# A change to a kernel

A Trainium2 kernel in raw Bass. Each change is traced through the code before it is run; then its result is given, and at the end why.

## The inputs

From the reference program:

~~~python
D_MODEL = 1024
BATCH = 1
SEQ = 512
DEPTH = 2
ROPE_THETA = 10000.0
QBLOCK = 128
NORM_EPS = 1e-6
NEG_INF = -1e30
MLA_HEADS = 8
MLA_Q_LORA = 384
MLA_KV_LORA = 256
MLA_NOPE = 64
MLA_ROPE = 32
MLA_V = 64
SWA_HEADS = 8
SWA_KV_HEADS = 2
SWA_HD = 64
SWA_WINDOW = 128
DIFF_HEADS = 4
DIFF_HD = 64
FOX_HEADS = 8
FOX_HD = 64
FORGET_BIAS_MEAN = 3.0
EVEN_WIDTH = MLA_HEADS * MLA_V + SWA_HEADS * SWA_HD
ODD_WIDTH = DIFF_HEADS * 2 * DIFF_HD + FOX_HEADS * FOX_HD
EVEN_SPLITS = [MLA_Q_LORA, MLA_KV_LORA, MLA_ROPE, SWA_HEADS * SWA_HD,
               SWA_KV_HEADS * SWA_HD, SWA_KV_HEADS * SWA_HD, EVEN_WIDTH]
ODD_SPLITS = [DIFF_HEADS * 2 * DIFF_HD, DIFF_HEADS * 2 * DIFF_HD, DIFF_HEADS * 2 * DIFF_HD,
              FOX_HEADS * FOX_HD, FOX_HEADS * FOX_HD, FOX_HEADS * FOX_HD, FOX_HEADS, ODD_WIDTH]
EVEN_IN = sum(EVEN_SPLITS)
ODD_IN = sum(ODD_SPLITS)
N_MIXERS = 2
CONV_WIDTH = 31
HGRN_HEADS = 8
HGRN_DK = D_MODEL // HGRN_HEADS
CHUNK = 64
D_FF = 4 * D_MODEL
def setup_inputs(seed=0):
    out = dict(first_inputs(seed))
    for name, value in second_inputs(seed + 1).items():
        if name != "x":
            out[name + "_2"] = value
    return out
def setup_inputs(seed=0):
    import zlib
    import numpy as np
    out = dict(_drawn_inputs(seed))
    spreads = {}
    factors = {'b_ada': 2.865,
     'g_pre': 4.902,
     'g_post': 6.233,
     'ev_q_norm': 8.0,
     'ev_kv_norm': 8.0,
     'ev_sinks': 8.0,
     'od_subln': 34.402,
     'norm1_g_2': 4.009,
     'ada_b_2': 2.728,
     'conv_dw_b_2': 21.962,
     'conv_ln_g_2': 5.139,
     'conv_ln_b_2': 43.147,
     'hgrn_lb_logits_2': 8.0,
     'hgrn_gn_g_2': 6.204,
     'norm2_g_2': 4.842}
    for name, (base, spread) in spreads.items():
        noise = np.random.default_rng([zlib.crc32(name.encode()), seed]).standard_normal(out[name].shape)
        drawn = base * np.exp(spread * noise) if base else spread * noise
        out[name] = __import__('jax').numpy.asarray(drawn.astype(out[name].dtype))
    for name, factor in factors.items():
        out[name] = (out[name] * factor).astype(out[name].dtype)
    return out
~~~

## The kernel

This version passes the check below. Parts that the changes do not touch are left out, as marked.

~~~python
import itertools
import numpy as np
import concourse.bass as bass
from concourse import mybir
from contextlib import ExitStack
F32, F32R, BF16, U8 = mybir.dt.float32, mybir.dt.float32r, mybir.dt.bfloat16, mybir.dt.uint8
ALU, ACT, AX = mybir.AluOpType, mybir.ActivationFunctionType, mybir.AxisListType
P, S, D = 128, 512, 1024
C = D // P
NT = S // P
RING = 4
RAW_RING = 3
AHEAD = RING - 1
ADA_RING = 2
ADA_FIRST = 16
# ... lines 16 to 18 left out
TAPS = 31
PAD = TAPS // 2
FF_GROUP = 8
def columns(parts):
    at, where = 0, {}
    for name, n in parts:
        where[name] = (at, n)
        at += n
    return where, at
VECTORS, NV = columns([
# ... lines 29 to 35 stand in the diff
def shape_tables():
    t = np.zeros((P, NTAB), np.float32)
    def put(name, a):
        at, n = TABLES[name]
        t[:a.shape[0], at:at + n] = a
    put("ident", np.eye(P, dtype=np.float32))
    put("ones", np.ones((P, P), np.float32))
    p64 = np.zeros((P, P), np.float32)
# ... lines 44 to 74 left out
def chunked(v):
    v = np.asarray(v).reshape(-1, P)
    return v.T
def pack_vectors(I):
    v = np.zeros((P, NV), np.float32)
    def put(name, a):
        at, n = VECTORS[name]
        v[:a.shape[0], at:at + n] = a
    for l in (0, 1):
        put(f"b_ada{l}", chunked(I["b_ada"][l])); put(f"ada_b{l}", chunked(I["ada_b_2"][l]))
    put("g_pre", chunked(I["g_pre"])); put("g_post", chunked(I["g_post"]))
    put("q_norm", chunked(I["ev_q_norm"])); put("kv_norm", chunked(I["ev_kv_norm"]))
    put("sinks", np.broadcast_to(I["ev_sinks"].reshape(1, 8), (P, 8)))
    put("forget", I["od_forget_bias"].reshape(8, 1))
    put("lam", np.broadcast_to(I["od_lambda"].reshape(1, 256), (P, 256)))
    put("subln", chunked(I["od_subln"]))
    put("norm1", chunked(I["norm1_g_2"])); put("norm2", chunked(I["norm2_g_2"]))
    put("dw_w", I["conv_dw_w_2"][0].reshape(TAPS, 8, P).transpose(2, 1, 0).reshape(P, 8 * TAPS))
# ... lines 93 to 98 stand in the diff
    return w[:, col:col + m].reshape(k, P, m).transpose(1, 0, 2).reshape(P, k * m)
def weight_tiles(I):
    ev, od, hg, ci = I["ev_w_in"][0], I["od_w_in"][0], I["hgrn_w_in_2"][0], I["conv_w_in_2"][0]
    out = []
    out += [tile_of(ev, c) for c in (0, 128, 256, 384, 512, 576)]
    out += [tile_of(ev, 672 + 128 * j) for j in (4, 5, 0, 1, 2, 3)]
    out += [tile_of(ev, 1440 + 128 * j) for j in (4, 5, 6, 7, 0, 1, 2, 3)]
    out += [tile_of(I["ev_w_uq"][0], 96 * h, 96) for h in range(8)]
# ... lines 107 to 115 left out
    for l in (0, 1):
# ... lines 117 to 120 left out
        else:
            for h in range(8):
                out += [tile_of(hg, 1024 * part + 128 * h) for part in range(5)]
            out += [tile_of(I["hgrn_w_out_2"][0], 128 * j) for j in range(8)]
        for g in range(4):
            out += [tile_of(I["mlp_w1_2"][l], 1024 * g + 128 * j) for j in range(8)]
            out += [tile_of(I["mlp_w2_2"][l][1024 * g:1024 * (g + 1)], 128 * j) for j in range(8)]
    full = np.zeros((len(out), P, D), np.float32)
    for n, t in enumerate(out):
        full[n, :, :t.shape[1]] = t
    return full
# ... lines 132 to 137 stand in the diff
    return np.ascontiguousarray(np.broadcast_to(np.stack([I["c"][0], I["c_2"][0]])[None], (P, 2, D)))
N_TILES = 20 + 16 + 16 + 33 + 8 + 24 + 64 + 48 + 64
N_ADA = 144
PARTITION_END = 229344
class Signal:
    def __init__(self, sem):
        self.sem, self.total = sem, 0
    def take(self, n):
        m = Mark(self.sem, self.total)
        self.total += n
        return m
class Mark:
    def __init__(self, sem, base):
        self.sem, self.base = sem, base
    def at(self, k, less=0):
        return k + (self.base - less)
def build(nc, x_in, vec_in, tab_in, mask_in, w_in, ada_in, cond_in, out):
    ctx = ExitStack()
    with ctx:
        sems = {}
        free_places = {"a_split": 2, "glu": 2}
        def signal(name):
            if name not in sems:
                sems[name] = Signal(ctx.enter_context(nc.semaphore(name)))
                sems[name].total = free_places.get(name, 0)
            return sems[name]
        def sb(name, shape, dt=F32):
            return ctx.enter_context(nc.sbuf_tensor(name, shape, dt))
        XT = sb("xT", [P, C, S])
        hh_at = (nc.sbuf_base + 31) // 32 * 32
        hl_at = hh_at + 4 * C * S
        HH, HL = sb("h_hi", [P, C, S], F32R), sb("h_lo", [P, C, S], F32R)
        assert nc.sbuf_base == hl_at + 4 * C * S
        RAW = sb("w_raw", [P, RAW_RING, D])
        WH, WL = sb("w_hi", [P, RING, D], F32R), sb("w_lo", [P, RING, D], F32R)
# ... lines 173 to 175 left out
        MOD, MODRAW = sb("mod", [P, N_ADA]), sb("mod_sums", [P, N_ADA])
        COND = sb("cond", [P, D])
        GAIN = sb("gains", [P, 64])
# ... lines 179 to 184 left out
        def view(kb, shape, size=None):
            n = int(np.prod(shape))
            a = AR[:, int(kb * 256):int(kb * 256) + n]
            if len(shape) == 1:
                return a
            names = "abcd"[:len(shape)]
            return a.rearrange(f"p ({' '.join(names)}) -> p {' '.join(names)}", **{names[i]: shape[i] for i in range(len(shape))})
        def place_at(name, offset, shape, dt=F32):
            return nc.alloc_sbuf_tensor_at(name, shape, dt, offset=offset)
        bank = [ctx.enter_context(nc.psum_tensor(f"bank{i}", [P, S], F32)) for i in range(8)]
        def vec(name, i=0, n=1):
            at, _ = VECTORS[name]
            return VEC[:, at + i:at + i + n]
# ... lines 198 to 204 left out
        first_ada = [ctx.enter_context(nc.semaphore(f"first_ada{i}")) for i in range(ADA_FIRST // 2)]
        cond_in_sbuf = ctx.enter_context(nc.semaphore("cond_in_sbuf"))
        x_here = Mark(ctx.enter_context(nc.semaphore("x_here")), 0)
        ones_here = Mark(ctx.enter_context(nc.semaphore("ones_here")), 0)
        vectors_in = ctx.enter_context(nc.semaphore("vectors_in"))
# ... lines 210 to 214 left out
        ada_summed = ctx.enter_context(nc.semaphore("ada_summed"))
        out_sent = ctx.enter_context(nc.semaphore("out_sent"))
        class Own:
            def __init__(self, name):
                self.sem, self.n = ctx.enter_context(nc.semaphore(name)), 0
# ... lines 220 to 234 left out
        def after(mark, k):
            return Mark(mark.sem, mark.base + k)
        next_tile = [0]
        tile_width = []
        bank_read = {}
# ... lines 240 to 243 left out
        def ada_next(tiles):
            places = {}
            for t in tiles:
                if ada_given[0] < N_ADA:
                    places[t] = (ada_given[0],)
                    ada_given[0] += 1
            return places
        class Stage:
            steps = 1
            def pe(self, e): pass
            def act(self, e): pass
            def dve(self, e): pass
            def pool(self, e): pass
            def pe_step(self, e, i): self.pe(e)
            def act_step(self, e, i): self.act(e)
# ... lines 259 to 266 stand in the diff
                self.lo = lo if callable(lo) else lambda k: lo[:, k, :]
                next_tile[0] += count
                tile_width.extend([K * M] * count)
                if isinstance(chunks, Mark):
                    chunks = [after(chunks, k) for k in range(K)]
                self.dve_work, self.chunks = dve_work, chunks
                self.ready, self.evac, self.who = ready, evac, evac_engine
                self.free = signal("evacuated_" + evac_engine).take(count)
                self.banks, self.before = [banks[t % len(banks)] for t in range(count)], []
                for t, b in enumerate(self.banks):
                    self.before.append(bank_read.get(b))
                    bank_read[b] = (self.free.sem, self.free.at(t + 1))
            def matmuls(self, t, ks):
                slot, o = (self.n0 + t) % RING, bank[self.banks[t]][0:self.M, :]
                for k in ks:
                    cols = slice(k * self.M, (k + 1) * self.M)
                    nc.tensor.matmul(o, WH[:, slot, cols], self.hi(k), start=(k == 0), stop=False)
                    nc.tensor.matmul(o, WH[:, slot, cols], self.lo(k), start=False, stop=False)
                    last = nc.tensor.matmul(o, WL[:, slot, cols], self.hi(k), start=False, stop=(k == self.K - 1))
                return last
            def place_of(self, i):
                t, p = i // self.parts, i % self.parts
# ... lines 289 to 294 stand in the diff
                            free_bank(pe, self.before[t])
                        if t == 0 and self.chunks[k]:
                            pe.wait_ge(self.chunks[k].sem, self.chunks[k].at(1))
                        last = self.matmuls(t, (k,))
                        if k == self.K - 1:
                            last.then_inc(tile_done, 1)
            def pe_step(self, pe, i):
                t, p = self.place_of(i)
# ... lines 303 to 313 left out
                for k in range(p * self.K // self.parts, (p + 1) * self.K // self.parts):
                    if self.chunks and t == 0 and self.chunks[k]:
                        pe.wait_ge(self.chunks[k].sem, self.chunks[k].at(1))
                    last = self.matmuls(t, (k,))
                if p == self.parts - 1:
                    last.then_inc(tile_done, 1)
# ... lines 320 to 334 left out
            def dve_step(self, dve, i):
                t, p = self.place_of(i)
                for t in range(self.outer) if i == 0 else (t,):
                    self.dve_tile(dve, t, p)
# ... lines 339 to 351 left out
        class Interleaved(Project):
            def pe_part(self, pe, t, part):
                n = self.n0 + t
                if part == 0:
                    pe.wait_ge(*lower_half(n))
                    free_bank(pe, self.before[t])
                last = self.matmuls(t, range(part * self.K // 4, (part + 1) * self.K // 4))
                if part == 3:
                    last.then_inc(tile_done, 1)
            def act_part(self, act, t):
                n = self.n0 + t
                self.evacuate(act, t)
                split_hi(act, n + AHEAD)
            def dve_part(self, dve, t):
                split_lo(dve, self.n0 + t + AHEAD)
        def plain_evac(dst, at, func=ACT.Copy, rows=slice(0, P)):
            place = dst if callable(dst) else lambda k: dst[:, k, :]
            def evac(eng, b, t, j, half, free):
# ... lines 370 to 399 stand in the diff
        class ModBias(Stage):
            def __init__(self, first, end):
                self.first, self.end, self.read = first, end, signal("mod_ready").take(1)
            def dve(self, dve):
                dve.wait_ge(ada_summed, self.end)
                n = self.end - self.first
                nc.vector.tensor_tensor(MOD[:, self.first:self.end], MODRAW[:, self.first:self.end], vec("b_ada0", self.first, n), ALU.add).then_inc(self.read.sem, 1)
                dve.wait_ge(self.read.sem, self.read.at(1))
        def norm_scratch(kb):
            return view(kb, (2, S)), view(kb + 4, (2, S)), view(kb + 8, (2, S)), view(kb + 12, (S,)), view(kb + 14, (S,))
        class Norm(Stage):
            def __init__(self, src, n, gain, bias, hi, lo, at, scratch_kb=16, ready=(), out=None, add=None, func=None, layer=False, sums=4, scratch=None):
# ... lines 412 to 422 left out
                bank_read[sums] = (self.std.sem, self.std.at(1))
                self.before_mean = bank_read.get(6)
                if layer:
                    bank_read[6] = (self.mean_ready.sem, self.mean_ready.at(1))
            def pe_step(self, pe, k):
                if k == 0:
                    for m, c in self.ready:
                        pe.wait_ge(m.sem, m.at(c))
                    free_bank(pe, self.before)
                    if self.layer:
                        free_bank(pe, self.before_mean)
                        for c in range(self.n):
                            nc.tensor.matmul(bank[6][:], ones, self.src(c), start=(c == 0), stop=(c == self.n - 1)).then_inc(self.sq_used.sem, 1)
                if k < self.n:
                    pe.wait_ge(self.sq_ready.sem, self.sq_ready.at(k + 1))
                    nc.tensor.matmul(self.bank[:], ones, self.sq[:, k % 2, :], start=(k == 0), stop=(k == self.n - 1)).then_inc(self.sq_used.sem, 1)
            def act_step(self, act, i):
# ... lines 440 to 458 left out
                    nc.scalar.activation(self.rstd[:], self.bank[:], ACT.Sqrt, bias=vec("eps"), scale=1.0 / (P * self.n)).then_inc(self.std.sem, 1)
                elif self.out is None and i <= 2 * self.n:
# ... lines 461 to 464 left out
                    t, hi = self.t[:, k % 2, :], self.hi[:, self.at + k, :]
# ... lines 466 to 472 left out
            def dve_step(self, dve, i):
# ... lines 474 to 488 left out
                if self.out is not None:
# ... lines 490 to 493 left out
                    if self.addto is None:
                        nc.vector.scalar_tensor_tensor(dst, self.src(k), self.gain(k), self.rstd[:], ALU.mult, ALU.mult).then_inc(self.t_ready.sem, 1)
                    else:
# ... lines 497 to 500 left out
                        nc.vector.tensor_tensor(dst, self.addto(k), self.t[:, k % 2, :], ALU.add).then_inc(self.t_ready.sem, 1)
                    return
                if k < self.n:
                    if k >= 2:
                        dve.wait_ge(self.split.sem, self.split.at(k - 1))
                    gain = 1.0 if self.func else self.gain(k)
                    nc.vector.scalar_tensor_tensor(self.t[:, k % 2, :], self.src(k), gain, self.rstd[:], ALU.mult, ALU.mult).then_inc(self.t_ready.sem, 1)
                if k >= 1:
                    j = k - 1
                    dve.wait_ge(self.h_ready.sem, self.h_ready.at(j + 1))
                    hi, lo = self.hi[:, self.at + j, :], self.lo[:, self.at + j, :]
                    if self.func or not self.bias:
                        h = self.h if self.func else self.t
                        nc.vector.tensor_tensor(lo, h[:, j % 2, :], hi.bitcast(F32), ALU.subtract).then_inc(self.split.sem, 1)
                    else:
                        nc.vector.scalar_tensor_tensor(lo, self.t[:, j % 2, :], self.bias(j), hi.bitcast(F32), ALU.add, ALU.subtract).then_inc(self.split.sem, 1)
        stat_column = itertools.cycle((96, 104, 112, 120))
        class TokenNorm(Stage):
            def __init__(self, src, n, gain, made, added=0, hi=None, lo=None, bias=None, out=None, add=None, func=None, centered=False, scratch_kb=16, banks=(4, 5), mod=None):
                self.src = src if callable(src) else lambda k: src[:, k, :]
                self.n, self.gain, self.added, self.hi, self.lo, self.bias = n, gain, added, hi, lo, bias
# ... lines 522 to 528 stand in the diff
                self.summed, self.rooted = signal("squares_summed").take(self.groups), signal("rooted").take(6 if centered else 2)
                self.spread, self.normed = signal("root_spread").take(1), signal("normed").take(n)
                self.h_ready, self.split = signal("gained").take(0 if out else n), signal("h_split").take(0 if out else n)
                self.banks = banks[:2 if centered else 1]
                self.before = [bank_read.get(b) for b in self.banks]
                for b in self.banks:
                    bank_read[b] = (self.normed.sem, self.normed.at(n))
                at = next(stat_column)
                self.root, self.mean = STAT[:, at:at + NT], STAT[:, at + NT:at + 2 * NT]
            def sum_block(self, to, rows, first):
                for j in range(NT):
                    last = nc.tensor.matmul(bank[self.banks[0]][:, to + j:to + j + 1], rows[:, j * P:(j + 1) * P], ones[:, 0:1],
                                            start=(first and j == 0), stop=True, skip_group_check=True)
                return last
            def pe_step(self, pe, i):
# ... lines 544 to 547 left out
                if m and i == n - 1:
                    pe.wait_ge(self.added_up.sem, self.added_up.at(m - 1))
                    self.sum_block(0, self.total, True).then_inc(self.summed.sem, 1)
# ... lines 551 to 559 left out
                elif i == n:
                    pe.wait_ge(self.rooted.sem, self.rooted.at(6 if self.centered else 2))
                    for b, columns in zip(self.banks, (self.root, self.mean)):
                        for j in range(NT):
                            last = nc.tensor.matmul(bank[b][:, j * P:(j + 1) * P], columns[:, j:j + 1].to_broadcast([P, P]), ident, start=True, stop=True)
                    last.then_inc(self.spread.sem, 1)
            def act_step(self, act, i):
# ... lines 567 to 579 left out
                        nc.scalar.activation(self.root, self.root, ACT.Sqrt, bias=vec("eps"), scale=1.0).then_inc(self.rooted.sem, 1)
                    else:
                        act.wait_ge(self.summed.sem, self.summed.at(self.groups))
                        nc.scalar.activation(self.root, bank[self.banks[0]][:, 0:NT], ACT.Sqrt, bias=vec("eps"), scale=1.0 / (P * n)).then_inc(self.rooted.sem, 1)
                    if self.func:
                        nc.scalar.activation(STAT[:, 95:96], vec("zero"), self.func)
                elif self.out is None and i <= 2 * n:
# ... lines 587 to 590 left out
                    t, hi = self.t[:, k % 2, :], self.hi[:, k, :]
# ... lines 592 to 598 left out
            def dve_step(self, dve, i):
# ... lines 600 to 630 left out
            def add_scaled(self, dve, k):
# ... lines 632 to 644 left out
                nc.vector.tensor_tensor(self.out(k), self.addto(k), self.t[:, k % 2, :], ALU.add).then_inc(self.normed.sem, 1)
            def scale(self, dve, k):
                if k == 0:
                    dve.wait_ge(self.spread.sem, self.spread.at(1))
                if k < self.n:
                    if k >= 2:
                        dve.wait_ge(self.split.sem, self.split.at(k - 1))
                    t, root = self.t[:, k % 2, :], bank[self.banks[0]][:]
                    if self.centered:
                        dve_done(nc.vector.tensor_tensor(t, self.src(k), root, ALU.mult))
                        dve.wait_ge(dve_done.sem, dve_done.n)
                        nc.vector.tensor_tensor(t, t, bank[self.banks[1]][:], ALU.add).then_inc(self.normed.sem, 1)
                    else:
                        nc.vector.scalar_tensor_tensor(t, self.src(k), self.gain(k), root, ALU.mult, ALU.mult).then_inc(self.normed.sem, 1)
                if k >= 1:
                    j = k - 1
                    dve.wait_ge(self.h_ready.sem, self.h_ready.at(j + 1))
                    hi, lo = self.hi[:, j, :], self.lo[:, j, :]
                    if self.func:
                        nc.vector.tensor_tensor(lo, self.h[:, j % 2, :], hi.bitcast(F32), ALU.subtract).then_inc(self.split.sem, 1)
                    else:
                        nc.vector.scalar_tensor_tensor(lo, self.t[:, j % 2, :], self.bias(j), hi.bitcast(F32), ALU.add, ALU.subtract).then_inc(self.split.sem, 1)
# ... lines 667 to 671 left out
        class Do(Stage):
            def __init__(self, pe=None, act=None, dve=None, pool=None):
                self._pe, self._act, self._dve, self._pool = pe, act, dve, pool
            def pool(self, e):
                if self._pool: self._pool(e)
            def pe(self, e):
                if self._pe: self._pe(e)
            def act(self, e):
# ... lines 680 to 690 stand in the diff
        def first_lo(pool):
            for n in range(AHEAD):
                split_lo(pool, n)
        def setup_dve(dve):
            dve.wait_ge(inputs_in, 32)
            for i, name in enumerate(("ident", "causal", "before")):
                nc.vector.tensor_copy(BM[:, i, :], tab(name)).then_inc(consts_ready.sem, 1)
            nc.vector.tensor_copy(MASKS[:].rearrange("p a b c -> p (a b c)"), view(64, (2 * len(LEVELS) * P,))).then_inc(consts_ready.sem, 1)
# ... lines 699 to 702 left out
        def second_cond_act(act):
            act.wait_ge(cond_in_sbuf, 32)
            nc.scalar.activation(COND[:], COND[:], ACT.Silu).then_inc(cond_ready.sem, 1)
        class Tokens(Stage):
            def __init__(self, items, ready=(), banks=(6, 7)):
                self.items, self.ready, self.banks, self.steps = items, ready, banks, len(items)
                self.done, self.copied = signal("v_transposed").take(len(items)), signal("v_copied").take(len(items))
                self.before = []
                for i in range(len(items)):
                    b = banks[i % len(banks)]
                    self.before.append(bank_read.get(b))
                    bank_read[b] = (self.copied.sem, self.copied.at(i + 1))
            def pe_step(self, pe, i):
# ... lines 716 to 725 left out
                for t in range(NT):
                    last = nc.tensor.transpose(b[:, t * w:(t + 1) * w], src[:, t * P:(t + 1) * P], tab("ident", slice(p0, p0 + w), p0, w))
                last.then_inc(self.done.sem, 1)
# ... lines 729 to 733 left out
        class Rope(Stage):
            def __init__(self, items, perm, cos, sin, t1, t2, ready=(), banks=(4, 5)):
                self.items, self.perm, self.cos, self.sin, self.t1, self.t2, self.ready = items, perm, cos, sin, t1, t2, ready
                self.banks, self.steps = banks, len(items)
                self.rotated, self.roped = signal("rotated").take(len(items)), signal("roped").take(len(items))
                self.before = []
                for i in range(len(items)):
                    b = banks[i % len(banks)]
                    self.before.append(bank_read.get(b))
                    bank_read[b] = (self.roped.sem, self.roped.at(i + 1))
            def pe_step(self, pe, i):
                if i == 0:
                    for m, k in self.ready:
                        pe.wait_ge(m.sem, m.at(k))
                z, rows, made = self.items[i]
                if made:
                    pe.wait_ge(made.sem, made.at(1))
                free_bank(pe, self.before[i])
                n = rows.stop - rows.start
                b = bank[self.banks[i % len(self.banks)]]
                nc.tensor.matmul(b[rows, :], tab(self.perm, rows, rows.start, n), z, start=True, stop=True).then_inc(self.rotated.sem, 1)
            def dve_step(self, dve, i):
# ... lines 756 to 769 left out
        class Copies(Stage):
            def __init__(self, items, on="pool"):
                self.items, self.on, self.steps = items, on, len(items)
                self.copied = signal("keys_copied_" + on).take(len(items))
# ... lines 774 to 779 left out
            def dve_step(self, dve, i):
                if self.on == "dve":
                    dst, src, made = self.items[i]
                    for m in made:
                        dve.wait_ge(m.sem, m.at(1))
                    if i:
                        dve.wait_ge(self.copied.sem, self.copied.at(i))
                    nc.vector.tensor_copy(dst, src).then_inc(self.copied.sem, 1)
        class Attention(Stage):
            TURN, SUM = 2, 3
            def __init__(self, heads, scale, finish, e, pt, ready=(), window=False, sink=None, forget=None, lam=None, dv=64, made=None):
# ... lines 791 to 809 left out
            def pe_step(self, pe, u):
                U = len(self.units)
# ... lines 812 to 858 left out
            def act_step(self, act, u):
                U = len(self.units)
# ... lines 861 to 882 left out
            def dve_step(self, dve, u):
                U = len(self.units)
# ... lines 885 to 940 left out
        class Keep:
            split = None
            def __init__(self, place):
                self.place = place
            def take(self, dve, g, read):
                nc.vector.tensor_copy(self.place(g), bank[7][:]).then_inc(read.sem, 1)
        class Gated:
            def __init__(self, n, gates, tmp, hi, lo, gated):
                self.gates, self.tmp, self.hi, self.lo, self.gated = gates, tmp, hi, lo, gated
                self.done = signal("out_split").take(n)
            def take(self, dve, g, read):
                dve.wait_ge(self.gated.sem, self.gated.at(g + 1))
                if g:
                    dve.wait_ge(self.done.sem, self.done.at(g))
                nc.vector.scalar_tensor_tensor(self.tmp[:], bank[7][:], 0.5, self.gates(g), ALU.mult, ALU.mult).then_inc(read.sem, 1)
                dve.wait_ge(read.sem, read.at(g + 1))
            def split(self, dve, g):
                dve_done(nc.vector.tensor_copy(self.hi(g), self.tmp[:]))
                dve.wait_ge(dve_done.sem, dve_done.n)
                nc.vector.tensor_tensor(self.lo(g), self.tmp[:], self.hi(g).bitcast(F32), ALU.subtract).then_inc(self.done.sem, 1)
        def weave(*tracks):
            order = []
            for n, (stage, start, every, *span) in enumerate(tracks):
                first, end = span or (0, stage.steps)
                order += [(start + every * (i - first), n, i, stage) for i in range(first, end)]
            for _, _, i, stage in sorted(order, key=lambda o: o[:3]):
                schedule.append((stage, i))
        def gate_gain(l):
            ready = signal("gains").take(1)
            def dve(d):
                nc.vector.tensor_tensor(GAIN[:, 8:16], MOD[:, 24 * l + 16:24 * l + 24], vec("g_post", 8 * l, 8), ALU.mult).then_inc(ready.sem, 1)
                d.wait_ge(ready.sem, ready.at(1))
            return Do(None, None, dve)
        def mod_gain(l):
            at = 24 * l
            ready = signal("gains").take(1)
            def dve(d):
                nc.vector.scalar_tensor_tensor(GAIN[:, 0:8], MOD[:, at + 8:at + 16], 1.0, vec("g_pre", 8 * l, 8), ALU.add, ALU.mult).then_inc(ready.sem, 1)
# ... lines 979 to 982 left out
        class GateProject(Project):
            def __init__(self, count, K, M, hi, lo, place, **more):
                self.place, self.turned_on = place, signal("gate_tanh").take(count)
                Project.__init__(self, count, K, M, hi, lo, [], self.times, evac_engine="dve", **more)
            def times(self, dve, b, t, j, half, free):
                dve.wait_ge(self.turned_on.sem, self.turned_on.at(t + 1))
                nc.vector.scalar_tensor_tensor(self.place(t), self.place(t), 1.0, b[:], ALU.add, ALU.mult).then_inc(free.sem, 1)
            def act_step(self, act, i):
                Project.act_step(self, act, i)
                t, p = i // self.parts, i % self.parts
                if t and (p == 1 or t == self.count):
# ... lines 994 to 1006 stand in the diff
                      ready=[(after(a1.free, 3), 2)], sums=7)
            tv = Tokens([(Z[:, SV, :], 0, P, VS, after(a1.free, SV))], banks=(6,))
            whole = slice(0, P)
            r2 = Rope([(Z[:, z, :], whole, after(a1.free, z)) for z in (SK, SQ, SQ + 1, SQ + 2, SQ + 3)], "perm64", "cos64", "sin64", view(44, (S,)), view(46, (S,)))
            keys = Copies([(Z[0:64, SV, :], Z[0:64, SK, :], (r2.roped, tv.copied)), (Z[64:128, SV, :], Z[0:64, SK, :], ()),
                           (Z[0:64, SK, :], Z[64:128, SK, :], ())], on="dve")
            weave((a1, 2, 1), (Do(constants_pe, None, setup_dve), 3.1, 1), (nq, 3.2, 1, 0, 4), (nk, 6.4, 1, 0, 3), (r2, 7.3, 1, 0, 1), (tv, 8.4, 1), (keys, 8.5, 0.1), (r2, 9.3, 1, 1, 5))
# ... lines 1014 to 1023 left out
            E, PT = [view(48 + 2 * r, (S,)) for r in range(4)], [view(56, (S,)), view(80, (S,))]
# ... lines 1025 to 1032 left out
            Y = lambda k: places[k][0][:, places[k][1], :]
# ... lines 1034 to 1038 left out
            def add(eng, b, t, j, half, free):
                nc.vector.tensor_tensor(Y(t), b[:], Y(t), ALU.add).then_inc(free.sem, 1)
# ... lines 1041 to 1047 left out
        def odd_norm(made):
            gains = mod_gain(1)
            return TokenNorm(XT, C, lambda k: GAIN[:, k:k + 1], made, hi=HH, lo=HL, bias=lambda k: MOD[:, 24 + k:25 + k], banks=(5,)), gains
        class HeadNorm(Stage):
            def __init__(self, items, gates, hi, lo, scale, sq, tmp, sums, ready, gated, free):
                self.items, self.gates, self.hi, self.lo, self.scale, self.sq, self.tmp = items, gates, hi, lo, scale, sq, tmp
                n = len(items)
                self.n, self.steps, self.ready, self.gated, self.free = n, 3 * n + 1, ready, gated, free
                self.squared, self.summed, self.rooted = signal("head_squared").take(n), signal("head_summed").take(n), signal("head_rooted").take(2)
                self.spread, self.scaled, self.split = signal("head_spread").take(n), signal("head_scaled").take(n), signal("head_split").take(n)
                self.bank, self.before = bank[sums], bank_read.get(sums)
                bank_read[sums] = (self.scaled.sem, self.scaled.at(n))
                self.root = STAT[:, 48:48 + NT * n]
            def pe_step(self, pe, i):
# ... lines 1062 to 1064 left out
                if i < n:
                    pe.wait_ge(self.squared.sem, self.squared.at(i + 1))
                    for j in range(NT):
                        last = nc.tensor.matmul(self.bank[:, NT * i + j:NT * i + j + 1], self.sq[i % 2][:, j * P:(j + 1) * P], ones[:, 0:1], start=True, stop=True)
                    last.then_inc(self.summed.sem, 1)
                elif n < i <= 2 * n:
# ... lines 1071 to 1074 left out
                    for j in range(NT):
                        last = nc.tensor.matmul(self.bank[:, j * P:(j + 1) * P], self.root[:, NT * k + j:NT * k + j + 1].to_broadcast([P, P]), ident, start=True, stop=True)
# ... lines 1077 to 1087 left out
                    nc.scalar.activation(self.root, self.bank[:, 0:NT * n], ACT.Sqrt, bias=vec("eps"), scale=1.0 / P).then_inc(self.rooted.sem, 1)
            def dve_step(self, dve, i):
# ... lines 1090 to 1093 left out
                elif n < i <= 2 * n:
                    k = i - n - 1
                    src, gain = self.items[k]
# ... lines 1097 to 1111 left out
        class Split(Stage):
            def __init__(self, src, n, hi, lo, ready):
                self.src, self.n, self.hi, self.lo, self.ready = src, n, hi, lo, ready
                self.high, self.split = signal("o_hi").take(n), signal("o_split").take(n)
# ... lines 1116 to 1125 left out
        def odd_layer(n1):
            G, Z = view(0, (8, S)), view(16, (25, S))
# ... lines 1128 to 1165 left out
            E, PT = [view(2 * r, (S,)) for r in range(6)], [view(12, (S,)), view(14, (S,))]
# ... lines 1167 to 1183 left out
            Y = view(50, (8, S))
# ... lines 1185 to 1246 left out
            def __init__(self, U, Y, diagonals, glu, on_pe, banks=(4, 5)):
                self.U, self.Y, self.diagonals, self.glu, self.on_pe, self.banks = U, Y, diagonals, glu, on_pe, banks
                self.steps = 2 * C
                self.ends = list(itertools.accumulate(TAPS - n + 1 for n in on_pe))
                self.taps, self.diagonal, self.summed = signal("taps").take(self.ends[-1]), signal("tap_diagonals").take(C), signal("taps_summed").take(C)
                self.before = [bank_read.get(b) for b in banks]
                for c in (C - 2, C - 1):
                    bank_read[banks[c % 2]] = (self.taps.sem, self.taps.at(self.ends[c]))
                self.made = [Mark(self.taps.sem, self.taps.base + self.ends[c] - 1) for c in range(C)]
# ... lines 1256 to 1294 left out
        def conv_layer(n1):
            W = S + 2 * PAD
            U, Y, SG = view(0, (8, W)), view(18, (8, S)), view(36, (2, S))
# ... lines 1298 to 1322 left out
        class Gates(Stage):
            def __init__(self, h, buf, projected, woven):
                self.h, self.buf, self.projected, self.woven = h, buf, projected, woven
                self.gated, self.mixed, self.logged = signal("gate_sigmoid").take(2), signal("gate_mixed").take(2), signal("gate_logged").take(2)
                self.kmul = signal("k_scaled").take(2)
            def act(self, act):
                B, K, Q, GF = (self.buf[k] for k in "B K Q GF".split())
# ... lines 1330 to 1349 left out
                    nc.vector.tensor_scalar(self.buf["K"][:, d, :], self.buf["K"][:, d, :], om, None, ALU.mult).then_inc(self.kmul.sem, 1)
# ... lines 1351 to 1355 left out
            def __init__(self, head, SQ, R, T):
                self.head, self.SQ, self.R, self.T = head, SQ, R, T
                self.squared, self.summed, self.rooted, self.applied = (signal(k).take(1) for k in ("o_squared", "o_square_summed", "o_square_read", "o_applied"))
                self.scaled = signal("o_rstd").take(1)
# ... lines 1360 to 1366 left out
                nc.scalar.activation(self.R, bank[4][:], ACT.Ln, bias=vec("eps"), scale=1.0 / P).then_inc(self.rooted.sem, 1)
# ... lines 1368 to 1374 left out
        class HgrnHead(Stage):
            def __init__(self, h, buf, gates, tokens, last_norm, weave=None):
                self.h, self.gates, self.tokens, self.last_norm, self.weave = h, gates, tokens, last_norm, weave
                self.Q, self.K, self.B, self.VT, self.A, self.AX = buf["Q"], buf["K"], buf["B"], buf["VT"], buf["A"], buf["AX"]
                self.DX, self.X, self.QS, self.KE, self.E2, self.OS, self.ET = (buf[k] for k in ("DX", "X", "QS", "KE", "E2", "OS", "ET"))
                self.dx, self.ex = signal("decay_ready").take(16), signal("decay_exp").take(18)
                self.x_ready, self.scored, self.picked = signal("level_ready").take(16), signal("level_scored").take(20), signal("level_picked").take(16)
                self.ax, self.pv = signal("cross_ready").take(4), signal("pv_done").take(2)
                self.summed = signal("o_copied").take(1)
                self.o_ready = signal("o_ready").take(1)
# ... lines 1385 to 1461 left out
            def dve(self, dve):
                def order3(a, c):
                    return a.rearrange("p (b c) -> p b c", c=c)
                for d in range(2):
                    B = self.B[:, d, :]
# ... lines 1467 to 1509 left out
                    for l, m in enumerate(LEVELS):
# ... lines 1511 to 1521 left out
                        if self.last_norm and (d, l) == (0, 2):
                            norm, dst, gain, gate = self.last_norm
# ... lines 1524 to 1557 left out
        def hgrn(n1):
            shared = dict(A=view(28, (S,)), DX=view(30, (2, S)), X=view(34, (2, S)), QS=view(38, (6 * P,)), KE=view(41, (S,)),
                          E2=view(43, (S,)), AX=view(45, (6 * P,)), VT=view(48, (NT, P)), OS=view(50, (S,)), ET=STAT[:, 90:94])
            T, SQ, R = view(52, (S,)), view(54, (S,)), view(56, (S,))
# ... lines 1562 to 1565 left out
            def head_evac(buf):
                places = [buf["Q"], buf["B"][:, 0, :], buf["B"][:, 1, :], buf["VF"], buf["GF"]]
                def evac(eng, b, t, j, half, free):
# ... lines 1569 to 1595 left out
            last = (norm.applied, 1)
            so = run(Split(OH, C, HH, HL, ready=[last]))
            pr = Project(8, C, P, HH, HL, [], residual(96 + 16), evac_engine="dve", chunks=so.split, outer=3)
            n2, gains = second_norm(1, 1, pr.free, added=6)
            weave((pr, 2, 1), (gains, 2.1, 1), (n2, 3.2, 0.2, 0, 3), (n2, 4.2, 1, 3, 8), (n2, 8.3, 1, 8, 9))
            return n2
        final = mlp(1, hgrn(mlp(0, conv_layer(odd_layer(even_layer())))))
# ... lines 1603 to 1605 left out
        def _(sp):
            def weight(n):
                raw = n % RAW_RING
                if n >= RAW_RING:
                    sp.wait_ge(*lower_half(n - RAW_RING))
                sp.dma_start(RAW[:, raw, 0:tile_width[n]], w_in[n, :, 0:tile_width[n]]).then_inc(arrived[raw], 16)
            def modulation(a):
                place = a - ADA_FIRST
                slot = place % ADA_RING
                if place >= ADA_RING:
# ... lines 1616 to 1624 stand in the diff
                    weight(g - 2)
            sp.dma_start(TAB[:, 2 * P:], tab_in[:, 2 * P:]).then_inc(inputs_in, 16)
            sp.dma_start(view(64, (2 * len(LEVELS) * P,)), mask_in).then_inc(inputs_in, 16)
            ada_behind = {s.n0 + t: a for s, i in schedule if i == 0 and isinstance(s, Project) for t, tiles in s.ada.items() for a in tiles}
            order = [ada_behind[n] for n in sorted(ada_behind)]
            assert order == list(range(ADA_FIRST, N_ADA))
            for a in range(ADA_FIRST, ADA_FIRST + ADA_RING):
                modulation(a)
            for n in range(N_TILES):
# ... lines 1634 to 1636 left out
                if a == 47:
                    sp.wait_ge(ada_summed, 48)
                    sp.dma_start(COND[:], cond_in[:, 1, :]).then_inc(cond_in_sbuf, 16)
                if a is not None and a + ADA_RING < N_ADA:
                    modulation(a + ADA_RING)
            for k in range(C):
                sp.wait_ge(final.normed.sem, final.normed.at(k + 1))
                sp.dma_start(out[k * P:(k + 1) * P, :], XT[:, k, :]).then_inc(out_sent, 16)
            sp.wait_ge(out_sent, 16 * C)
# ... lines 1646 to 1665 left out
def kernel(**inputs):
    import concourse.bacc as _bacc
    from concourse.bass_utils import run_bass_kernel_spmd as _run
    I = {k: np.ascontiguousarray(v) for k, v in inputs.items()}
# ... lines 1670 to 1684 left out
~~~

## The check

Each version is built for the chip and then run in the instruction-level simulator with its race detector on. The run must end, and the outputs must be finite and agree with the reference within bounds. A version can fail by a data race, a semaphore race, a deadlock, NaN or inf, wrong values, a read of memory that it has not written, or a refusal by the build. The simulator fills memory that was never written with NaN and refuses most reads of bytes that still belong to an earlier tile. The race detector takes semaphore waits and drains, with what follows from them, as order. Queue order serves between TensorE's matmuls and transposes, except in the row-tile case below; on another engine it does not order a compute instruction's write after an earlier compute instruction's read, whatever the distance. It also counts as data races, when nothing orders them, two engines on one PSUM bank and 32-partition quadrant, reads included; two matmuls from different row tiles of one tiling mode into one bank and quadrant; and two Pool instructions in which different Q7 cores both read or both write the same 16 partitions, the cores being counted from each operand's start partition. A wait on an engine's compute instruction covers its earlier compute instructions. Most reads of SBUF or PSUM bytes last written under another tensor's name are refused, padding included.

## Change 1, to the kernel above

~~~diff
--- before.py
+++ after.py
@@ -29,7 +29,7 @@
     ("b_ada0", 24), ("b_ada1", 24), ("ada_b0", 48), ("ada_b1", 48),
     ("g_pre", 16), ("g_post", 16), ("q_norm", 3), ("kv_norm", 2), ("sinks", 8), ("forget", 1),
     ("lam", 256), ("subln", 1), ("norm1", 16), ("norm2", 16), ("dw_w", TAPS * 8), ("dw_b", 8),
-    ("ln_g", 8), ("ln_b", 8), ("lb", 16), ("gn", 8), ("final", 8), ("eps", 1), ("zero", 1)])
+    ("ln_g", 8), ("ln_b", 8), ("lb", 16), ("gn", 8), ("final", 8), ("eps", 1), ("zero", 1), ("cond", 8)])
 TABLES, NTAB = columns([("ident", P), ("ones", P), ("perm64", P), ("perm96", P), ("causal", P),
                         ("before", P), ("cos64", S), ("sin64", S), ("cos96", S),
                         ("sin96", S)])
@@ -93,6 +93,7 @@
     put("dw_b", chunked(I["conv_dw_b_2"])); put("ln_g", chunked(I["conv_ln_g_2"])); put("ln_b", chunked(I["conv_ln_b_2"]))
     put("lb", chunked(I["hgrn_lb_logits_2"])); put("gn", chunked(I["hgrn_gn_g_2"])); put("final", chunked(I["final_g_2"]))
     put("eps", np.full((P, 1), EPS, np.float32))
+    put("cond", chunked(I["c"][0]))
     return v
 def tile_of(w, col, m=P):
     k = w.shape[0] // P
@@ -132,6 +133,8 @@
 def ada_tiles(I):
     first = [j for k in range(C) for j in (k, C + k)] + list(range(2 * C, 24))
     out = [I["w_ada"][l][:, 128 * j:128 * j + 128].T for l in (0, 1) for j in (first if l == 0 else range(24))]
+    for k in range(C):
+        out[2 * k + 1] = tile_of(I["w_ada"][0], 128 * (C + k))
     out += [I["ada_w_2"][l][:, 128 * j:128 * j + 128].T for l in (0, 1) for j in range(48)]
     return np.ascontiguousarray(np.stack(out))
 def cond_rows(I):
@@ -259,8 +262,8 @@
             def dve_step(self, e, i): self.dve(e)
             def pool_step(self, e, i): self.pool(e)
         class Project(Stage):
-            def __init__(self, count, K, M, hi, lo, ready, evac, evac_engine="act", dve_work=None, chunks=None, ada=None, banks=(0, 1, 2, 3), parts=1, outer=1):
-                self.ada, self.parts, self.outer = ada or {}, parts, outer
+            def __init__(self, count, K, M, hi, lo, ready, evac, evac_engine="act", dve_work=None, chunks=None, ada=None, banks=(0, 1, 2, 3), parts=1, outer=1, ahead=None):
+                self.ada, self.parts, self.outer, self.ahead = ada or {}, parts, outer, ahead
                 self.steps = count * parts + (1 if parts > 1 else 0) - (outer - 1)
                 self.n0, self.count, self.K, self.M = next_tile[0], count, K, M
                 self.hi = hi if callable(hi) else lambda k: hi[:, k, :]
@@ -289,6 +292,8 @@
                 return (t + self.outer - 1 if i else 0), p
             def first_tiles(self, pe):
                 for k in range(self.K):
+                    if self.ahead:
+                        self.ahead(pe, k)
                     for t in range(self.outer):
                         if k == 0:
                             pe.wait_ge(*lower_half(self.n0 + t))
@@ -370,30 +375,48 @@
                 nc.scalar.activation(place(t + at)[rows, :], b[rows, :], func).then_inc(free.sem, 1)
             return evac
         class FirstAda(Stage):
-            def __init__(self):
-                self.steps = C
-                self.read = signal("mod_ready").take(C)
-                self.gained = signal("gains").take(C)
-            def dve_step(self, dve, k):
+            def __init__(self, number):
+                self.steps, self.number = 2 * C, number
+                self.scaled = signal("first_scales").take(C)
+                self.plus_one = signal("mod_ready").take(1)
+                bank_read[number] = (ada_summed, 2 * C)
+            def pe_part(self, pe, k):
+                if k == 0:
+                    pe.wait_ge(cond_ready.sem, cond_ready.at(2))
+                pe.wait_ge(first_ada[k], 16)
+                for j in range(C):
+                    last = nc.tensor.matmul(bank[self.number][:, k:k + 1], first_tiles[:, 2 * k + 1, j * P:(j + 1) * P], vec("cond", j),
+                                            start=(k == 0 and j == 0), stop=True, skip_group_check=True)
+                last.then_inc(self.scaled.sem, 1)
+            def pe_step(self, pe, k):
+                if k == 0:
+                    self.pe_part(pe, 0)
+            def ahead(self, pe, k):
+                if k + 1 < C:
+                    self.pe_part(pe, k + 1)
+            def dve_step(self, dve, i):
+                k = i // 2
+                if i % 2:
+                    self.gain(dve, k)
+                    return
                 if k == 0:
                     dve.wait_ge(cond_ready.sem, cond_ready.at(1))
                     dve.wait_ge(vectors_in, 16)
+                    nc.vector.tensor_scalar(GAIN[:, 8:16], vec("b_ada0", C, C), 1.0, None, ALU.add).then_inc(self.plus_one.sem, 1)
+                    dve.wait_ge(self.plus_one.sem, self.plus_one.at(1))
                 dve.wait_ge(first_ada[k], 16)
-                for part in range(2):
-                    t, to = 2 * k + part, C * part + k
-                    nc.vector.tensor_tensor_reduce(first_tiles[:, t, :], first_tiles[:, t, :], COND[:], 1.0, 0.0, ALU.mult, ALU.add,
-                                                   MODRAW[:, to:to + 1]).then_inc(ada_summed, 1)
+                nc.vector.tensor_tensor_reduce(first_tiles[:, 2 * k, :], first_tiles[:, 2 * k, :], COND[:], 1.0, vec("b_ada0", k), ALU.mult, ALU.add,
+                                               MOD[:, k:k + 1]).then_inc(ada_summed, 1)
+            def gain(self, dve, k):
+                dve.wait_ge(self.scaled.sem, self.scaled.at(k + 1))
+                nc.vector.tensor_scalar(GAIN[:, k:k + 1], bank[self.number][:, k:k + 1], GAIN[:, 8 + k:9 + k], vec("g_pre", k), ALU.add, ALU.mult).then_inc(ada_summed, 1)
                 dve.wait_ge(ada_summed, 2 * k + 2)
-                nc.vector.tensor_tensor(MOD[:, k:C + k + 1:C], MODRAW[:, k:C + k + 1:C], vec("b_ada0", k, C + 1)[:, ::C], ALU.add).then_inc(self.read.sem, 1)
-                dve.wait_ge(self.read.sem, self.read.at(k + 1))
-                nc.vector.tensor_scalar(GAIN[:, k:k + 1], MOD[:, C + k:C + k + 1], 1.0, vec("g_pre", k), ALU.add, ALU.mult).then_inc(self.gained.sem, 1)
-                dve.wait_ge(self.gained.sem, self.gained.at(k + 1))
         first_tiles = view(0, (ADA_FIRST, D))
         def ada_tile(dve, a):
             place = a - ADA_FIRST
             slot = place % ADA_RING
             if a == 48:
-                dve.wait_ge(cond_ready.sem, cond_ready.at(2))
+                dve.wait_ge(cond_ready.sem, cond_ready.at(3))
             dve.wait_ge(ada_arrived[slot], 16 * (place // ADA_RING + 1))
             nc.vector.tensor_tensor_reduce(ADA[:, slot, :], ADA[:, slot, :], COND[:], 1.0, 0.0, ALU.mult, ALU.add,
                                            MODRAW[:, a:a + 1]).then_inc(ada_summed, 1)
@@ -522,7 +545,7 @@
                 self.out, self.addto, self.func, self.centered, self.mod = out, add, func, centered, mod
                 self.made = [after(made, k) for k in range(n)] if isinstance(made, Mark) else made
                 self.sq, self.t, self.h = view(scratch_kb, (2, S)), view(scratch_kb + 4, (2, S)), view(scratch_kb + 8, (2, S))
-                self.total = view(scratch_kb + 12, (S,))
+                self.total = view(scratch_kb + 12, (S,)) if added else None
                 self.steps = 2 * n + 2
                 self.squared, self.added_up = signal("squared").take(n), signal("squares_added").take(max(added - 1, 0))
                 self.groups = n - added + (1 if added else 0)
@@ -680,11 +703,13 @@
                 if self._act: self._act(e)
             def dve(self, e):
                 if self._dve: self._dve(e)
-        cond_ready = signal("cond_ready").take(2)
+        cond_ready = signal("cond_ready").take(3)
         consts_ready = signal("consts_ready").take(4)
         def setup_act(act):
             act.wait_ge(cond_in_sbuf, 16)
             nc.scalar.activation(COND[:], COND[:], ACT.Silu).then_inc(cond_ready.sem, 1)
+            act.wait_ge(vectors_in, 16)
+            nc.scalar.activation(vec("cond", 0, 8), vec("cond", 0, 8), ACT.Silu).then_inc(cond_ready.sem, 1)
         def first_hi(act):
             for n in range(AHEAD):
                 split_hi(act, n)
@@ -994,13 +1019,14 @@
                     act.wait_ge(tile_done, self.n0 + t + RING)
                     nc.scalar.activation(self.place(t - 1), bank[self.banks[t - 1]][:], ACT.Tanh, scale=0.5).then_inc(self.turned_on.sem, 1)
         def even_layer():
-            n1 = Norm(XT, C, lambda k: GAIN[:, k:k + 1], lambda k: MOD[:, k:k + 1], HH, HL, 0,
-                      scratch=(view(72, (2, S)), view(76, (2, S)), None, view(80, (S,)), None), ready=[(x_here, 16), (ones_here, 16)])
-            weave((n1, -1, 0.1, 0, C), (FirstAda(), 0, 1), (n1, 1.5, 1, C, C + 1), (Do(act=first_hi, pool=first_lo), 1.6, 1), (n1, 2.6, 0.75, C + 1, 2 * C + 2))
+            n1 = TokenNorm(XT, C, lambda k: GAIN[:, k:k + 1], [after(x_here, 15)] * C, hi=HH, lo=HL, bias=lambda k: MOD[:, k:k + 1], scratch_kb=72)
+            first = FirstAda(5)
+            weave((Do(pe=lambda pe: pe.wait_ge(ones_here.sem, 16), act=lambda act: act.wait_ge(vectors_in, 16)), -2, 1), (n1, -1, 0.1, 0, C), (n1, 0.2, 1, C, C + 1),
+                  (first, 0, 0.5), (n1, 0.55, 1, C + 1, 2 * C + 1), (Do(act=first_hi, pool=first_lo), 1.6, 1), (n1, 7.6, 1, 2 * C + 1, 2 * C + 2))
             G, Q, KV, Z = view(0, (8, S)), view(16, (8, S)), view(32, (8, S)), view(48, (12, S))
             VM, VS, tmp = view(72, (NT, 8, 64)), view(80, (NT, P)), view(82, (S,))
             KR, SK, SV, SQ = 5, 6, 7, 8
-            a1 = Project(12, C, P, HH, HL, [], plain_evac(Z, 0), chunks=n1.split, ada=ada_next(range(12)), outer=3)
+            a1 = Project(12, C, P, HH, HL, [], plain_evac(Z, 0), chunks=n1.split, ada=ada_next(range(12)), outer=3, ahead=first.ahead)
             nq = Norm(Z[:, 0:3, :], 3, lambda k: vec("q_norm", k), None, HH, HL, 0, scratch=(view(16, (2, S)), view(20, (2, S)), None, view(28, (S,)), None),
                       ready=[(a1.free, 3)], sums=6)
             nk = Norm(Z[:, 3:5, :], 2, lambda k: vec("kv_norm", k), None, HH, HL, 4, scratch=(view(24, (2, S)), view(72, (2, S)), None, view(30, (S,)), None),
@@ -1616,9 +1642,9 @@
                     sp.wait_ge(ada_summed, a - ADA_RING + 1)
                 sp.dma_start(ADA[:, slot, :], ada_in[a, :, :]).then_inc(ada_arrived[slot], 16)
             sp.dma_start(COND[:], cond_in[:, 0, :]).then_inc(cond_in_sbuf, 16)
-            sp.dma_start(XT[:], x_in.rearrange("(c p) s -> p c s", p=P)).then_inc(x_here.sem, 16)
             sp.dma_start(VEC[:], vec_in).then_inc(vectors_in, 16)
             sp.dma_start(TAB[:, 0:2 * P], tab_in[:, 0:2 * P]).then_inc(ones_here.sem, 16)
+            sp.dma_start(XT[:], x_in.rearrange("(c p) s -> p c s", p=P)).then_inc(x_here.sem, 16)
             for g in range(ADA_FIRST // 2):
                 sp.dma_start(first_tiles[:, 2 * g:2 * g + 2, :], ada_in[2 * g:2 * g + 2, :, :].rearrange("a p m -> p a m")).then_inc(first_ada[g], 16)
                 if 2 <= g < 2 + RAW_RING:
~~~

### Trace

1. The hunks in order.
- `VECTORS` gains `("cond", 8)`; `pack_vectors` fills it from `I["c"][0]`.
- `ada_tiles` replaces entries 2k+1 with `tile_of` layouts.
- `Project` gains `ahead`, called in `first_tiles` at the head of each k.
- `FirstAda` has 2C steps. It uses bank 5, `first_scales`, one `mod_ready`, `ada_summed`, GAIN[:, 8:16] and MOD[:, 0:8].
- `ada_tile` waits `cond_ready` 3 at a == 48.
- `TokenNorm.total` becomes optional.
- `cond_ready` takes 3, and `setup_act` adds a Silu on the VEC columns.
- `even_layer` uses `TokenNorm` (bank 4, scratch 72) with a new weave; a1 gets `ahead=first.ahead`.
- The sync queue loads VEC and `TAB[:, 0:2 * P]` before XT.

2. Layout and values. For l = 0 `first` is 0, C, 1, C+1, ..., so entry 2k+1 is column block C+k. `tile_of(w, 128*(C+k))` puts w[jP+p, col+m] at [p, jP+m], shape 128 x 1024, the same as the transposed entries. `chunked(c)` puts c[jP+p] at [p, j]. The matmul of block j with `vec("cond", j)` sums over p, and eight of them give the scale for column k. `gain` then computes (bank + (b_ada0 + 1)) * g_pre, which is the old formula. The shift is seeded with `vec("b_ada0", k)` and lands in MOD[:, k]. The values agree.

3. Accumulation bits in bank 5. `start=(k == 0 and j == 0)` clears the whole bank once. For k=0, j=1..7 accumulate in column 0. For k=1, j=0 finds column 1's bit clear and overwrites; k=7 does the same in column 7. The Trainium skill's PSUM page allows `first_mm` only on the first matmul there when groups use disjoint columns. Closed.

4. Does `cond` exist before it is read? `setup_act` waits `vectors_in` 16, then runs Silu in place as its second `cond_ready` increment. PE waits `cond_ready` 2 in `pe_part(0)`. The third increment is `second_cond_act`, which waits `cond_in_sbuf` 32; that DMA follows `ada_summed` 48. So thresholds 1, 2 and 3 have distinct causes in ACT order. Closed.

5. Counts of `ada_summed`. Step 2k increments once (reduce) and step 2k+1 once (gain), so k=0 reaches 2, k=3 reaches 8 and k=7 reaches 16, as before. `gain(k)` waits 2k+2 on DVE, which makes MOD[:, k] and GAIN[:, k] complete before the scale step reads GAIN. ACT's bias read follows `normed`, a later DVE instruction, and a wait covers earlier ones. `plus_one` is waited before GAIN[:, 8:16] is read.

6. Could PE and DVE deadlock? DVE's weave is gain(0) at 0.5, n1 step 9 at 0.55, reduce 1 at 1, gain(1) at 1.5, n1 step 10 at 1.55. With n = 8 and 2n+2 steps, step 9 fits `scale(0)` and step 10 `scale(1)`, which issues split(0) after t(1). Hence split(0) needs gain(1), which needs `pe_part(1)`. PE's `ahead(0)` runs `pe_part(1)` before waiting for chunk 0. At the last trip `ahead(7)` does nothing, and `scale(8)` at 7.6 gives split(7). No cycle.

7. Scratch: sq at 72-76, t at 76-80, h at 80-84 KiB; `total` is not built. `tmp` at 82-84 is already part of the arena. `first_tiles` ends at 64 KiB. ACT evacuations over it wait for `tile_done`, which covers PE's earlier reads of the odd tiles. The `made` marks give 15 + 1 = 16 for `x_here`.

8. Bank 5 is now written by PE and read by DVE. Question: is each `pe_part(k+1)` ordered against the read of column k in `gain(k)`? `gain(k)` waits `self.scaled.at(k + 1)`, so `pe_part(k)` precedes it. `pe_part(k+1)` waits only `first_ada[k+1]`.
- Middle trip, k=3: PE reaches `ahead(3)` after waiting chunk 2, that is split(2). Split(2) is issued in `scale(3)` at 3.55, after gain(3) at 3.5. A wait covers earlier instructions of the engine, so gain(3) precedes `pe_part(4)`. Ordered.
- Last trip, k=6: chunk 5 is split(5), issued in `scale(6)` after gain(6). `pe_part(7)` is ordered.
- First trip, k=0: `ahead(0)` runs before any chunk wait. The PE queue holds `pe_part(0)` at 0, n1 step 8 at 0.2, then a1's `first_tiles`. In `first_tiles`, `self.ahead(pe, k)` comes before `lower_half` and before `self.chunks[k]`.

9. Could the spread step supply the missing order? It waits `self.rooted.at(2)`. One increment is ACT's Sqrt; the other stands in left-out `dve_step` lines, but in step 8 it would be at 0.2, ahead of gain(0) at 0.5. Such a wait reaches reduce 0 and not gain(0). `spread` is signalled from PE to DVE, the wrong direction. `first_ada[1]` comes from a DMA whose sync queue waits for nothing from DVE there: `weight(g - 2)` starts at g=2, and its first three tiles do not wait. a1 has `ready=[]`.

10. So `gain(0)`, a DVE read of bank 5 column 0, and `pe_part(1)`, eight matmuls into bank 5 column 1, both follow `pe_part(0)` with no printed edge between them. The columns differ, but bank and all four quadrants are the same. The Trainium skill's PSUM page says collision goes by bank and quadrant, not address. The DMA gap may usually keep them apart in time, yet time is not order.

11. Later users of bank 5: `bank_read[5] = (ada_summed, 16)` makes r2 wait until gain(7) is done, and bank 4 is released by `normed` 8. Those handoffs close. In `gain` the bank is the only tensor input and both pointer scalars are fp32 in SBUF, so the operands fit VectorE. The pointer seed of `tensor_tensor_reduce` is not settled by the Trainium skill.

12. Weighing: arithmetic, counts and progress close, and seven of the eight handoffs close or have no successor. The first handoff, gain(0) against `pe_part(1)`, stays unordered on every schedule by the printed lines. The forecast is a data race by PSUM bank; the remaining doubt is the unseen position of the second `rooted` increment.

Verdict before the run: it fails with a data race (chance of passing: 27 in 100).

### Result

The version failed with a data race.

~~~text
PsumBankConflict: PSUM bank conflict (core 0): DVE READ(bank5) and the earlier PE WRITE(bank5) both use PSUM bank 5, partitions 0-31, and nothing orders them: the earlier instruction is PE instruction #49 and engine DVE is only synchronized with PE instructions through #40.
Prior Instruction I-996 :  PE Matmult out=[dt.float32@bank5_set+1:[[512, 128], [1, 1]]] in=[dt.float32@vectors_set+789:[[793, 128], [1, 1]], dt.float32@arena_set+3584:[[21504, 128], [1, 128]]] start_tensor_calc=False stop_tensor_calc=True tile_size=(128, 128) tile_position=(0, 0) 
Current Instruction I-14924 : DVE TensorScalarPtr wait:S[first_scales]>=1 out=[dt.float32@gains_set:[[64, 128], [1, 1]]] in=[dt.float32@bank5_set:[[512, 128], [1, 1]], dt.float32@gains_set+8:[[64, 128], [1, 1]], dt.float32@vectors_set+144:[[793, 128], [1, 1]]] op0=AluOpType.add reverse0=False op1=AluOpType.mult reverse1=False apply_transpose=False is_tensor_scalar_addr=False is_scalar_tensor_tensor=False is_tensor_tensor_scan=False negate_second_output=False  update:S[ada_summed]++1
~~~

## Trying a fix

Step 10 found this. The DVE read is `gain(0)`, waiting `first_scales` 1, covering PE through #40. PE #49 writes column 1 from `arena` 3584, tile 3: `pe_part(1)`, block 4. The repair owes each later part a wait for the preceding gain; `pe_part` serves all.

~~~diff
--- before.py
+++ after.py
@@ -384,4 +384,6 @@
                 if k == 0:
                     pe.wait_ge(cond_ready.sem, cond_ready.at(2))
+                if k:
+                    pe.wait_ge(ada_summed, 2 * k)
                 pe.wait_ge(first_ada[k], 16)
                 for j in range(C):
~~~

Count 2k is reached by `gain(k - 1)`, so its read of bank 5 precedes `pe_part(k)`, and `first_scales` orders the other direction. That gain needs only `pe_part(k - 1)` and splits of earlier chunks, so no cycle appears. The counted increments precede the later ones through the DVE's own wait. Remaining risk is a fault hidden behind the first: the pointer seed of the reduce, or the shifted `stat_column` cycle in left-out lines. Chance of passing: 85 in 100.

The patched version passed the check.

The patched version passed and was not run on a chip. The run confirms the missing edge, and the wait cures it. "The repair owes each later part a wait" is false: only `pe_part(1)` lacked one; for k >= 2 the chunk waits already order the gain. "needs only" is false too: DVE also waits for `first_ada`, `cond_ready` and `vectors_in` before `gain(0)`, and for `spread` before `gain(1)`. Given up is the overlap of `pe_part(1)` with `gain(0)`.

## Why change 1 failed

The rule, stated by the check and the Trainium skill's PSUM page, is that two engines conflict on a bank and quadrant even at different columns.

Before the change both sums were `tensor_tensor_reduce` on VectorE into MODRAW, so no TensorE write met this read.

An overlap on a chip (not run) would raise `PSUM_COLLISION` and could spoil the read, so harm is real.

The trace in hindsight. Steps 8 to 10 hold and decided it. Recounted: `gain(3)` at 3.5 precedes `scale(3)` at 3.55, so `pe_part(4)` is ordered; `gain(1)` to `gain(6)` are ordered, and `gain(7)` has no successor, seven of eight.

Steps 6 and 9 lean on left-out `dve_step` lines, for step 9's second `rooted` increment and for step 6's "step 9 fits `scale(0)`". The result settles the first: no order came from it. The pointer seed of `tensor_tensor_reduce` left open in step 11 stands unchanged in the patched version, which passed; no fault was reported there.

To carry over. When TensorE work is hoisted ahead of a stage's waits and fills one PSUM bank column by column while VectorE reads earlier columns, check each read against the next column's matmuls by bank and quadrant, the first trip above all.
